# A change to a kernel

A Trainium2 kernel in raw Bass. Each change is traced through the code before it is run; then its result is given, and at the end why.

## The inputs

From the reference program:

~~~python
D_MODEL = 1024
BATCH = 1
SEQ = 512
DEPTH = 2
CHUNK = 64
N_MIXERS = 2
FOX_HEADS = 8
FOX_HEAD_DIM = D_MODEL // FOX_HEADS
Q_BLOCK = 128
RET_HEADS = 4
RET_QK_DIM = D_MODEL // RET_HEADS
RET_V_DIM = 2 * D_MODEL // RET_HEADS
D_FF = -(-8 * D_MODEL // (3 * 256)) * 256
ROPE_BASE = 10000.0
EPS = 1e-6
N_FOX_LAYERS = (DEPTH + 1) // 2
N_RET_LAYERS = DEPTH // 2
N_NSA_LAYERS = (DEPTH + N_MIXERS - 1) // N_MIXERS
N_DIFF_LAYERS = DEPTH // N_MIXERS
REL_BUCKETS = 32
REL_MAX_DIST = 128
N_BIAS_MAPS = 16
NSA_HEADS = 16
NSA_GROUPS = 4
NSA_HPG = NSA_HEADS // NSA_GROUPS
NSA_HEAD_DIM = D_MODEL // NSA_HEADS
NSA_WIDTH = NSA_HEADS * NSA_HEAD_DIM
NSA_KV = NSA_GROUPS * NSA_HEAD_DIM
CMP_BLOCK = 32
CMP_STRIDE = 16
CMP_HIDDEN = 2 * NSA_HEAD_DIM
SEL_BLOCK = 64
SEL_TOPK = 8
WINDOW = 512
NSA_QBLOCK = 64
NSA_SPLIT_SIZES = [NSA_WIDTH] + [NSA_KV] * 6 + [3 * NSA_HEADS, NSA_WIDTH]
NSA_IN = sum(NSA_SPLIT_SIZES)
DIFF_HEADS = 8
DIFF_HALF = D_MODEL // (2 * DIFF_HEADS)
def setup_inputs(seed=0):
    out = dict(first_inputs(seed))
    for name, value in second_inputs(seed + 1).items():
        if name != "x":
            out[name + "_2"] = value
    return out
def setup_inputs(seed=0):
    import zlib
    import numpy as np
    out = dict(_drawn_inputs(seed))
    spreads = {}
    factors = {}
    for name, (base, spread) in spreads.items():
        noise = np.random.default_rng([zlib.crc32(name.encode()), seed]).standard_normal(out[name].shape)
        drawn = base * np.exp(spread * noise) if base else spread * noise
        out[name] = __import__('jax').numpy.asarray(drawn.astype(out[name].dtype))
    for name, factor in factors.items():
        out[name] = (out[name] * factor).astype(out[name].dtype)
    return out
~~~

## The kernel

This version passes the check below. Parts that the changes do not touch are left out, as marked.

~~~python
import math
from contextlib import ExitStack
import numpy as np
import concourse.bass as bass
from concourse import mybir
F32 = mybir.dt.float32
F32R = mybir.dt.float32r
ACT = mybir.ActivationFunctionType
ALU = mybir.AluOpType
AX = mybir.AxisListType
S = 512
D = 1024
FF = 2816
EPS = 1e-6
NEG = -1e30
BIG = 3e38
LAMBDA_INIT = 0.8 - 0.6 * math.exp(-0.3)
BUCKET_STARTS = (16, 19, 21, 24, 27, 31, 35, 40, 46, 52, 59, 67, 77, 87, 99, 113)
def bucket(lag):
    if lag < 16:
        return lag
    return 15 + sum(lag >= b for b in BUCKET_STARTS)
# ... lines 23 to 40 left out
    seen = (p[:, None] // 64) <= (t[None, :] // 64)
# ... lines 42 to 50 left out
    def __init__(self, sem, step=1):
        self.sem, self.step, self.value = sem, step, 0
    def up(self):
        self.value += self.step
        return (self.sem, self.value)
class Queue:
    def __init__(self, engine, sem):
        self.engine = engine
        self.done = Counter(sem)
        self.waited = {}
        self.last = None
    def wait(self, *tokens):
        for t in tokens:
            if t is None:
                continue
            if isinstance(t, list):
                self.wait(*t)
                continue
            sem, value = t
            if self.waited.get(id(sem), 0) >= value:
                continue
            self.waited[id(sem)] = value
            self.engine.wait_ge(sem, value)
    def do(self, fn, *tokens):
        self.wait(*tokens)
        tok = self.done.up()
        fn(self.engine).then_inc(tok[0], 1)
        self.last = tok
        return tok
    def quiet(self, fn, *tokens):
        self.wait(*tokens)
        fn(self.engine)
    def dma(self, fn, counter, *tokens):
        self.wait(*tokens)
        tok = counter.up()
        fn(self.engine).then_inc(tok[0], 16)
        return tok
class Ring:
    def __init__(self, bufs):
        self.bufs = bufs
        self.free = [[] for _ in bufs]
        self.n = 0
    def take(self):
        i = self.n % len(self.bufs)
        self.n += 1
        return i, self.bufs[i], self.free[i]
def build(nc, I, C, out, scratch):
    ctx = ExitStack()
    with ctx:
        names = [0]
        def sem(name):
            return ctx.enter_context(nc.semaphore(name))
        def alloc(stack, name, shape, dt=F32):
            names[0] += 1
            return stack.enter_context(nc.sbuf_tensor(f"{name}_{names[0]}", shape, dt))
        pe, act, dve = Queue(nc.tensor, sem("s_pe")), Queue(nc.scalar, sem("s_act")), Queue(nc.vector, sem("s_dve"))
        pool, sp = Queue(nc.gpsimd, sem("s_pool")), Queue(nc.sync, sem("s_sp"))
        def everyone():
            return [q.last for q in (pe, act, dve, pool) if q.last]
        bank = [ctx.enter_context(nc.psum_tensor(f"bank{i}", [128, 512], F32)) for i in range(8)]
        bank_free = [[] for _ in range(8)]
        X = alloc(ctx, "x", [128, 4, D])
# ... lines 113 to 123 left out
        def load(dst, src, *tokens):
            c = misc_sems[misc_n[0] % len(misc_sems)]
            misc_n[0] += 1
            return pool.dma(lambda e: e.dma_start(dst, src), c, (c.sem, c.value) if c.value else None, *tokens)
        raw_sem = [Counter(sem(f"s_raw{i}"), 16) for i in range(4)]
        raw_ring, hl_ring = Ring(raws), Ring(hls)
        specs = []
        def tiles(w, r0, nk, c0, nc_):
            return w[r0:r0 + nk * 128, c0:c0 + nc_].rearrange("(t p) n -> p t n", p=128)
        def plan(name, r0, nk, cols):
            specs.append((name, r0, nk, cols))
        W = {
# ... lines 136 to 139 left out
        def block8(name, cols):
            nk = 1024 // sum(n for _, n in cols)
            for r0 in range(0, D, nk * 128):
                plan(name, r0, nk, cols)
        FFG = [(0, 256)] + [(256 + g * 512, 512) for g in range(5)]
        def plan_ffn(i):
            def gu(g):
                c0, n = FFG[g]
                block8(f"ffi{i}", [(c0, n)])
                block8(f"ffi{i}", [(FF + c0, n)])
            def o(g):
                c0, n = FFG[g]
                for half in range(2):
                    for r0 in range(c0, c0 + n, 256):
                        plan(f"ffo{i}", r0, 2, [(half * 512, 512)])
# ... lines 155 to 219 left out
        def mm(dst, lhsT, rhs, start, stop):
            return lambda e: e.matmul(dst, lhsT, rhs, start=start, stop=stop)
        def product(mode, n_rows, banks, operand, ready, width, evacuate):
# ... lines 223 to 227 left out
            while k0 < n_rows:
                j, wh, wl, nk, wtok = hl_done.pop(cursor["use"])
                cursor["use"] += 1
                first, last = k0 == 0, k0 + nk == n_rows
                for o in range(n_out):
                    if first:
                        pe.wait(bank_free[banks[o]])
                    pe.wait(wtok)
                    for k in range(nk):
# ... lines 237 to 247 left out
                        for q, (x, y) in enumerate(parts):
                            start = first and k == 0 and q == 0
                            stop = last and k == nk - 1 and q == 2
                            fn = mm(dst, x, y, start, stop)
                            if stop or (k == nk - 1 and q == 2 and o == n_out - 1):
# ... lines 253 to 255 left out
                            else:
                                pe.quiet(fn)
                    if last:
                        bank_free[banks[o]] = evacuate(o, bank[banks[o]], t)
                k0 += nk
                split_next()
        late = []
        def turn_late(last=3):
            while late and late[0][0] <= last:
                late.pop(0)[1]()
        held = []
        def release():
            if held:
                j, t = held.pop(0)
                hl_ring.free[j] = [t]
                split_next()
# ... lines 272 to 309 left out
        def swap_banks():
            flip[0] ^= 1
        def banks4():
            flip[0] ^= 1
            return [0, 1, 2, 3] if flip[0] else [4, 5, 6, 7]
        def ht(k):
            return HTh[:, k, :], HTl[:, k, :]
        def project(mode, width, evacuate, operand=ht, ready=ht_ready):
            product(mode, 8, banks4(), operand, ready, width, evacuate)
# ... lines 319 to 351 left out
        def project_by_tile(evacuate, operand=ht, ready=ht_ready):
            product_by_tile([(4, banks4(), evacuate)], operand, ready)
        def rstd(cells, ss, scale, *tokens):
            v, r, a, out_ = cells
            t = dve.do(lambda e: e.tensor_scalar(v, ss, scale, EPS, ALU.mult, ALU.add), *tokens)
            t = act.do(lambda e: e.activation(a, v, ACT.Sqrt), t)
            t = dve.do(lambda e: e.reciprocal(r, a), t)
            t = dve.do(lambda e: e.tensor_tensor(a, r, r, ALU.mult), t)
            t = dve.do(lambda e: e.scalar_tensor_tensor(out=a, in0=a, scalar=-0.5, in1=v, op0=ALU.mult, op1=ALU.mult), t)
            t = dve.do(lambda e: e.scalar_tensor_tensor(out=out_, in0=a, scalar=1.5, in1=r, op0=ALU.add, op1=ALU.mult), t)
            return out_, t
        class Rows:
            def __init__(self, stack, gain_row, fetch=load):
                self.gain = alloc(stack, "gain", [128, D])
                self.junk = alloc(stack, "junk", [128, 512])
                self.cells = alloc(stack, "cells", [128, 4, 8])
                self.phase = everyone()
                t = fetch(self.gain[:, :], gain_row.partition_broadcast(128), self.phase)
                if fetch is load:
                    self.t_gain = pool.do(lambda e: e.tensor_scalar(self.gain[:, :], self.gain[:, :], -0.5, None, ALU.mult), t)
                else:
                    self.t_gain = act.do(lambda e: e.activation(self.gain[:, :], self.gain[:, :], ACT.Copy, scale=-0.5), t)
                self.sums = [[] for _ in range(4)]
                self.t_junk = list(self.phase)
            def squares(self, t, src, *tokens):
                if src.shape[-1] == D:
                    self.squares(t, src[:, 0:512], *tokens)
                    return self.squares(t, src[:, 512:D], *tokens)
                c = len(self.sums[t])
                tok = act.do(lambda e: e.activation(self.junk[:, :], src, ACT.Square, scale=1 / 32, accum_out=self.cells[:, t, c:c + 1]),
                             self.t_junk, *tokens)
                self.t_junk = [tok]
                self.sums[t].append(tok)
                return tok
            def root(self, t):
                v, a, r, n, o = (self.cells[:, t, c:c + 1] for c in range(2, 7))
                m0, m1 = self.cells[:, t, 0:1], self.cells[:, t, 1:2]
                t = dve.do(lambda e: e.scalar_tensor_tensor(out=v, in0=m0, scalar=EPS, in1=m1, op0=ALU.add, op1=ALU.add),
                           self.sums[t])
                t = act.do(lambda e: e.activation(a, v, ACT.Sqrt), t)
                t = dve.do(lambda e: e.reciprocal(r, a), t)
                t = dve.do(lambda e: e.scalar_tensor_tensor(out=n, in0=r, scalar=r, in1=v, op0=ALU.mult, op1=ALU.mult), t)
                t = dve.do(lambda e: e.scalar_tensor_tensor(out=o, in0=n, scalar=3.0, in1=r, op0=ALU.subtract, op1=ALU.mult), t)
                return o, t
        class IntoHT(Rows):
            def __init__(self, stack, gain_row, fetch=load):
                super().__init__(stack, gain_row, fetch)
                self.t_xn = {}
            def scale(self, t):
                r, tr = self.root(t)
                b = xn[t % 2]
                self.t_xn[t] = dve.do(lambda e: e.scalar_tensor_tensor(
                    out=b[:, :], in0=X[:, t, :], scalar=r, in1=self.gain[:, :],
                    op0=ALU.mult, op1=ALU.mult), tr, self.t_gain, x_ready[t], xn_free[t % 2])
# ... lines 406 to 424 left out
            def turn(t):
                norm.turn(t, [t, t + 4], stop[t])
# ... lines 427 to 458 left out
        def add_and_square(norm):
            def first(half, t, ps, tok):
                free = add_to_x(half)(t, ps, tok)
                norm.squares(t, X[:, t, half * 512:half * 512 + 512], free)
                return free
            return first
        def add_to_x(half):
            def evac(t, ps, tok):
                xs = X[:, t, half * 512:half * 512 + 512]
                d = dve.do(lambda e: e.tensor_tensor(xs, xs, ps[:, :], ALU.add), tok, x_ready[t])
                x_ready[t] = [d]
                return [d]
            return evac
        def pair(ps_ap, h_ap, l_ap, *tokens):
            t1 = act.do(lambda e: e.activation(h_ap, ps_ap, ACT.Copy), *tokens)
            t2 = dve.do(lambda e: e.tensor_tensor(l_ap, ps_ap, h_ap.bitcast(F32), ALU.subtract), t1, *tokens)
            return [t1, t2]
        def lag_bias(buf, row, first, n):
            return bass.AP(tensor=buf[:, :].tensor, offset=first, ap=[[row, 128], [-1, n]])
        def softmax_rows(items, trows, seconds, s_banks, t_banks, phase):
# ... lines 479 to 508 left out
            def stage_weigh(n):
                state[n] = (state[n], items[n]["weigh"](state[n]))
            def stage_join(n):
                parts, tok = state[n]
                if "join" in items[n]:
                    tok = items[n]["join"](parts, tok)
                for m, (ti, si, *_) in enumerate(parts):
                    small_free[si] = [tok]
                    if m == 1:
                        rows[1].free[ti] = [tok]
                state[n] = (parts, tok)
# ... lines 520 to 539 left out
            N = len(items)
# ... lines 541 to 553 left out
        SM = 12
        smalls = alloc(ctx, "smalls", [128, SM, 4])
        def ffn(i, make_closing, extra=None):
            with ExitStack() as stack:
# ... lines 558 to 569 left out
                    def evac_gate(f, ps, tok):
                        t = act.do(lambda e: e.activation(sg[:, f, :], ps[:, :], ACT.Silu), tok, sg_free[f])
                        sig[f] = t
                        return [t]
                    def evac_up(f, ps, tok):
                        t = dve.do(lambda e: e.tensor_tensor(pr[:, f, :], ps[:, :], sg[:, f, :], ALU.mult),
                                   tok, sig[f], pr_free[f])
                        sg_free[f] = [t]
                        h = act.do(lambda e: e.activation(ah[g % 2][:, f, :], pr[:, f, :], ACT.Copy), t, a_free[g % 2])
                        l = dve.do(lambda e: e.tensor_tensor(al[g % 2][:, f, :], pr[:, f, :],
                                                             ah[g % 2][:, f, :].bitcast(F32), ALU.subtract), h)
                        pr_free[f] = [l]
                        a_ready.setdefault(g, []).append([[h, l]] * 4)
                        return [t]
                    project_by_half(evac_gate) if g == 0 else project("F", n, evac_gate)
                    project("F", n, evac_up)
                def down(g, evac):
                    operand = lambda k: (ah[g % 2][:, k, :], al[g % 2][:, k, :])
                    if g == 5:
                        product_by_tile([(2, banks4(), evac(0)), (2, banks4(), evac(1))], operand, a_ready[g])
                        return
                    for half in range(2):
                        product("T", FFG[g][1] // 128, banks4(), operand, a_ready[g], 512, evac(half))
                    a_free[g % 2] = [pe.last]
                close = make_closing(stack)
                gate(0)
# ... lines 596 to 602 left out
        def down_from_ht(evac, operand=ht, ready=ht_ready):
            project("T", 512, evac(0), operand, ready)
            project_by_tile(evac(1), operand, ready)
        def to_norm(stack, gain_row, weights_first=False):
            norm = IntoHT(stack, gain_row)
            return closing(norm, add_and_square(norm), None, weights_first)
        t_scr = [None]
        def bias_rows(stack):
# ... lines 611 to 613 left out
            phase = everyone()
            ones_t = pool.do(lambda e: e.memset(tab[32:33, :], 1.0), phase)
            t_tab = load(tab[0:32, :], I["rel_bias_table_2"], phase)
            t_oh = load(oh[:, :], C["c_bucket"], phase)
            def products():
                rv_t = []
                for half in range(2):
                    hs = slice(half * 512, half * 512 + 512)
                    b = banks4()[3]
                    pe.wait(bank_free[b], ones_t, t_tab, t_oh)
                    t = pe.do(lambda e: e.matmul(bank[b][0:16, :], tab[:, :], oh[:, hs], start=True, stop=True))
                    d = dve.do(lambda e: e.tensor_copy(rv[:, hs], bank[b][0:16, :]), t, phase)
                    bank_free[b] = [d]
                    rv_t.append(d)
                t_scr[0] = load(scratch, rv[:, :], rv_t)
# ... lines 629 to 632 left out
        def load_x(t):
            c = Counter(sem(f"s_x{t}"), 16)
            x_ready[t] = [sp.dma(lambda e: e.dma_start(X[:, t, :], x_rows[:, t, :]), c)]
# ... lines 636 to 655 left out
        with ExitStack() as stack:
            qT = alloc(stack, "qT", [128, 8, S])
            kT = alloc(stack, "kT", [128, 8, S])
            V = alloc(stack, "V", [128, 4, D])
# ... lines 660 to 672 left out
            def evac_f(f, ps, tok):
                z, u, lg, c = lf[:, 0, :], lf[:, 1, :], lf[:, 2, :], lf[:, 3, :]
                d = dve.do(lambda e: e.tensor_scalar(z, ps[0:8, :], bf[:, 0:1], None, ALU.add), tok, t_bf, phase)
                a = act.do(lambda e: e.activation(u, z, ACT.Abs), d)
                a = act.do(lambda e: e.activation(u, u, ACT.Exp, scale=-1.0), a)
                a = act.do(lambda e: e.activation(u, u, ACT.Ln, bias=1.0), a)
                g = dve.do(lambda e: e.scalar_tensor_tensor(out=lg, in0=z, scalar=0.0, in1=u, op0=ALU.min,
                                                            op1=ALU.subtract), a)
                o = dve.do(lambda e: e.memset(z, 1.0), g)
                t_f.append(dve.do(lambda e: e.tensor_tensor_scan(c, z, lg, 0.0, ALU.mult, ALU.add), o))
                return [d]
# ... lines 684 to 699 left out
            def evac_q(base):
                def evac(f, ps, tok):
                    t = act.do(lambda e: e.activation(qT[:, base + f, :], ps[:, :], ACT.Copy, scale=128 ** -0.5), tok, phase)
                    q_ready[base + f] = t
                    return [t]
                return evac
            def evac_k(base):
                def evac(f, ps, tok):
                    t = dve.do(lambda e: e.tensor_copy(kT[:, base + f, :], ps[:, :]), tok, phase)
                    k_ready[base + f] = t
                    return [t]
                return evac
            def evac_v(half):
                def evac(t, ps, tok):
                    d = dve.do(lambda e: e.tensor_copy(V[:, t, half * 512:half * 512 + 512], ps[:, :]), tok, phase)
                    v_ready.append(d)
                    return [d]
                return evac
            def head_prepare(h):
                j = h % 2
                a = [dve.do(lambda e: e.tensor_copy(Rc[j][r:r + 8, :], ident[r:r + 8, r + h:r + h + 1].to_broadcast([8, S])),
                            t_lr, t_id, lr_free[j]) for r in (0, 32)]
                c = [pool.do(lambda e: e.tensor_scalar(Lc[j][r:r + 8, :], ident[r:r + 8, r + h:r + h + 1].to_broadcast([8, S]),
                                                       -1.0, None, ALU.mult), t_lr, t_id, lr_free[j]) for r in (64, 96)]
                lr_tok[h] = a + c + t_lr
# ... lines 725 to 736 left out
            project("T", 512, evac_v(1))
            ht_done = [pe.last]
            p_free = [list(phase) for _ in range(3)]
            o_banks = [6, 7]
            def weigh_plain(parts):
                ti, si, buf, sm, te, width = parts[0]
                r = smalls[:, si, 2:3]
                t = dve.do(lambda e: e.reciprocal(r, sm), te)
                return dve.do(lambda e: e.tensor_scalar(buf, buf, r, None, ALU.mult), t, te)
            def fox_item(h, i):
                L = 128 * (i + 1)
                def scores(ps, free):
                    if i == 1 and h < 7:
                        head_prepare(h + 1)
                    pe.wait(free, q_ready[h], k_ready[h], lr_tok[h])
                    qs = slice(i * 128, i * 128 + 128)
                    pe.quiet(lambda e: e.matmul(ps[:, 0:L], qT[:, h, qs], kT[:, h, 0:L], start=True, stop=False))
                    t = pe.do(lambda e: e.matmul(ps[:, 0:L], Lc[h % 2][:, qs], Rc[h % 2][:, 0:L], start=False, stop=True))
                    if i == 3:
                        lr_free[h % 2] = [t]
                    return t
                s = (4 * h + i) % 3
                def dst():
                    return pT[s][:, 0:i + 1, :], p_free[s]
# ... lines 761 to 781 left out
        with ExitStack() as stack:
            V = alloc(stack, "Vr", [128, 4, 2048])
# ... lines 784 to 791 left out
            DT = alloc(sub, "DT", [128, 4, S])
# ... lines 793 to 800 left out
            def evac_rope(w, base):
                dst = qk[w]
                hold = {}
                def evac(f, ps, tok):
# ... lines 805 to 813 left out
                    a1 = dve.do(lambda e: e.tensor_tensor(dst[:, n, :], ps[:, :], cos, ALU.mult), tok, t_cs, phase)
                    g0 = pool.do(lambda e: e.tensor_tensor(dst[:, n - 1, :], dst[:, n - 1, :], tb[:, 1, :], ALU.subtract), a0, s1)
                    g1 = pool.do(lambda e: e.tensor_tensor(dst[:, n, :], dst[:, n, :], tb[:, 0, :], ALU.add), a1, s0)
                    tmp_ring.free[ti] = [g0, g1]
                    qk_ready[w][n - 1], qk_ready[w][n] = g0, g1
# ... lines 819 to 821 left out
            def evac_rv(h):
                def evac(t, ps, tok):
                    d = act.do(lambda e: e.activation(V[:, t, h * 512:h * 512 + 512], ps[:, :], ACT.Copy), tok, phase)
                    v_ready[h].append(d)
                    return [d]
                return evac
# ... lines 828 to 830 left out
                for w in range(2):
                    project("F", 512, evac_rope(w, half * 4))
                project("T", 512, evac_rv(1 + half))
            project("T", 512, evac_rv(3))
            p_free = [list(phase), xn_free[0] + xn_free[1]]
            y_ready = {}
            def ret_scores(h):
                toks = []
                pT = pTs[h % 2]
                for j in range(4):
                    n = 512 - 128 * j
                    pe.wait(bank_free[j], qk_ready[0][2 * h], qk_ready[0][2 * h + 1], qk_ready[1][2 * h], qk_ready[1][2 * h + 1])
                    for k in range(2):
                        (pe.do if k else pe.quiet)(lambda e, k=k: e.matmul(
                            bank[j][:, 0:n], qk[1][:, 2 * h + k, j * 128:j * 128 + 128],
                            qk[0][:, 2 * h + k, j * 128:], start=k == 0, stop=k == 1))
                    d = dve.do(lambda e: e.tensor_tensor(
                        pT[j][:, j * 128:], bank[j][:, 0:n], DT[:, h, 0:n], ALU.mult), pe.last, t_dt, p_free[h % 2])
                    bank_free[j] = [d]
                    toks.append(d)
                return toks
            def normalise(h, i, tok):
                m = h * 4 + i
                mean, var = mv[:, m, 0:1], mv[:, m, 1:2]
                a = dve.do(lambda e: e.bn_stats(bst[:, m, :], bank[4 + i][:, :]), tok, phase)
                a = dve.do(lambda e: e.bn_aggr(mv[:, m, :], bst[:, m, :]), a, phase)
                r, tr = rstd([vcell[:, c, m:m + 1] for c in range(4)], var, 1.0, a)
                nm = vcell[:, 4, m:m + 1]
                tn = dve.do(lambda e: e.scalar_tensor_tensor(out=nm, in0=mean, scalar=-1.0, in1=r, op0=ALU.mult, op1=ALU.mult),
                            tr, a)
                d = act.do(lambda e: e.activation(V[:, i, h * 512:h * 512 + 512], bank[4 + i][:, :], ACT.Identity,
                                                  bias=nm, scale=r), tn, tr, tok, pe.last)
                bank_free[4 + i] = [d]
                y_ready[(h, i)] = d
            ahead = ret_scores(0)
            for h in range(4):
                pT, p_tok = pTs[h % 2], ahead
                if h < 3:
                    ahead = ret_scores(h + 1)
                for i in (3, 2, 1, 0):
                    bi = 4 + i
                    pe.wait(bank_free[bi], v_ready[h])
                    for j in range(i + 1):
                        pe.wait(p_tok[j])
                        f = (lambda e, i=i, j=j, bi=bi, h=h, pT=pT: e.matmul(
                            bank[bi][:, :], pT[j][:, i * 128:i * 128 + 128], V[:, j, h * 512:h * 512 + 512],
                            start=j == 0, stop=j == i))
                        (pe.do if j == i else pe.quiet)(f)
                    normalise(h, i, pe.last)
                p_free[h % 2] = [pe.last]
            sub.close()
            flip[0] = 0
            for k in range(2):
                xn_free[k] = everyone()
            def evac_g(h):
                def evac(t, ps, tok):
                    ti, tb, free = tmp_ring.take()
                    a = act.do(lambda e: e.activation(tb[:, 0, :], ps[:, :], ACT.Silu), tok, free)
                    ys = V[:, t, h * 512:h * 512 + 512]
                    d = dve.do(lambda e: e.tensor_tensor(ys, ys, tb[:, 0, :], ALU.mult), a, y_ready[(h, t)])
                    tmp_ring.free[ti] = [d]
                    y_ready[(h, t)] = d
                    return [a]
                return evac
            for h in range(4):
                project("T", 512, evac_g(h))
            half_free = [[pe.last], [pe.last]]
            def turn(g):
                base = (g % 2) * 4
                b = banks4()
                for t in range(4):
                    bi = b[t]
                    pe.wait(bank_free[bi], y_ready[(g, t)])
                    for k in range(4):
                        fn = lambda e: e.transpose(bank[bi][:, k * 128:k * 128 + 128],
                                                   V[:, t, g * 512 + k * 128:g * 512 + k * 128 + 128], ident[:, :])
                        tt = pe.do(fn) if k == 3 else pe.quiet(fn)
                    pv = bank[bi][:, :].rearrange("p (k c) -> p k c", k=4)
                    ks, ts = slice(base, base + 4), slice(t * 128, t * 128 + 128)
                    bank_free[bi] = pair(pv, HTh[:, ks, ts], HTl[:, ks, ts], tt, half_free[g % 2])
                    for k in range(4):
                        ht_ready[base + k][t] = bank_free[bi]
            close = to_norm(stack, I["norm_ffn"][1])
            def out_group(g):
                base = (g % 2) * 4
                operand, ready = lambda k: ht(base + k), ht_ready[base:base + 4]
                if g == 3:
                    product_by_tile([(2, banks4(), close(0)), (2, banks4(), close(1))], operand, ready)
                    return
                for half in range(2):
                    product("T", 4, banks4(), operand, ready, 512, add_to_x(half))
                half_free[g % 2] = [pe.last]
            turn(0)
            for g in range(4):
                if g < 3:
                    turn(g + 1)
                out_group(g)
        def last_norm(stack):
            fin, norm = Rows(stack, I["final_norm"]), IntoHT(stack, I["norm_pre_2"][0])
            def between(t):
                r, tr = fin.root(t)
                x_ready[t] = [dve.do(lambda e: e.scalar_tensor_tensor(
                    out=X[:, t, :], in0=X[:, t, :], scalar=r, in1=fin.gain[:, :], op0=ALU.mult, op1=ALU.mult),
                    tr, fin.t_gain, x_ready[t])]
                norm.squares(t, X[:, t, :], x_ready[t])
            return closing(norm, add_and_square(fin), between)
        ffn(1, last_norm)
        def post_norm(gain_row, pre_row, operand=ht, ready=ht_ready):
            with ExitStack() as stack:
                post = Rows(stack, gain_row)
                Y = alloc(stack, "Y", [128, 4, D])
                norm = IntoHT(stack, pre_row) if pre_row is not None else None
                def first(half, t, ps, tok):
                    q = post.squares(t, ps[:, :], tok)
                    d = dve.do(lambda e: e.tensor_tensor(Y[:, t, half * 512:half * 512 + 512], ps[:, :],
                                                         post.gain[:, half * 512:half * 512 + 512], ALU.mult),
                               q, tok, post.t_gain, post.phase)
                    y_tok[t].append(d)
                    return [q, d]
                def between(t):
                    r, tr = post.root(t)
                    x_ready[t] = [dve.do(lambda e: e.scalar_tensor_tensor(
                        out=X[:, t, :], in0=Y[:, t, :], scalar=r, in1=X[:, t, :], op0=ALU.mult, op1=ALU.add),
                        tr, y_tok[t], x_ready[t])]
                    if norm:
                        norm.squares(t, X[:, t, :], x_ready[t])
                y_tok = [[] for _ in range(4)]
                if norm:
                    down_from_ht(closing(norm, first, between), operand, ready)
                    return
                def last(half):
                    def ev(t, ps, tok):
                        free = first(half, t, ps, tok)
                        if half:
                            between(t)
                            store(t)
                        return free
                    return ev
                down_from_ht(last, operand, ready)
        hold = ExitStack()
        Q0 = alloc(hold, "qn", [128, 8, S], F32R)
        def query(h):
            return Q0[:, h, :] if h < 8 else (HTh if h < 12 else HTl)[:, h % 4, :]
        def attended(t):
            return (HTh[:, 4 + t, :], HTl[:, 4 + t, :]) if t < 4 else (Q0[:, 2 * t - 8, :], Q0[:, 2 * t - 7, :])
        o_ready = [None] * 8
        with ExitStack() as stack:
            ks = alloc(stack, "ks", [128, 4, S], F32R)
            kw = alloc(stack, "kw", [128, 4, S], F32R)
            kl = [alloc(stack, "kl", [128, 2, S], F32R) for _ in range(2)]
            V = alloc(stack, "vn", [128, 4, S])
            Z = alloc(stack, "zn", [128, 8, S])
            kcmp = alloc(stack, "kcmp", [128, 4, 32], F32R)
            kcml = alloc(stack, "kcml", [128, 4, 32], F32R)
            vcmp = alloc(stack, "vcmp", [31, 4, 64])
            gate = alloc(stack, "gate", [128, 4, 48])
            anyc = alloc(stack, "anyc", [128, 4])
            BTs = [alloc(stack, "bt", [128, 896]) for _ in range(2)]
            phase = everyone()
            t_any = load(anyc[:, :], C["c_any"], phase)
            bt_free = [list(phase), list(phase)]
            bt_tok = {}
            def load_bt(h):
                src = bass.AP(tensor=scratch.tensor, offset=scratch.offset + h * 1024, ap=[[1, 128], [1, 896]])
                bt_tok[h] = load(BTs[h % 2][:, :], src, bt_free[h % 2], t_scr[0])
            load_bt(0)
            sub = ExitStack()
            kvc = [alloc(sub, "kvc", [128, 5, S]) for _ in range(2)]
            w2 = alloc(sub, "w2", [128, 2, 128])
            pev = alloc(sub, "pev", [128, 2])
            per = Z[0:32, 5, 0:128].rearrange("p (w n) -> p w n", w=2)
            gtf = Z[0:48, 7, :]
            hid = Z[:, 6, 0:248].rearrange("p (w n) -> p w n", w=2)
            t_gtf = []
            def evac_gate(f, ps, tok):
                t_gtf.append(act.do(lambda e: e.activation(gtf, ps[0:48, :], ACT.Sigmoid), tok, phase))
                return list(t_gtf)
            q_ready = [None] * 8
            part_free = [[], []]
            def evac_nq(base):
                def evac(f, ps, tok):
                    tile, b = base + f, f % 2
                    r = 64 * (tile // 2 % 2)
                    hi, lo = (x[:, b * S:b * S + S] for x in xn)
                    a = act.do(lambda e: e.activation(hi.bitcast(F32R), ps[:, :], ACT.Copy, scale=0.125), tok, part_free[b])
                    d = dve.do(lambda e: e.scalar_tensor_tensor(out=lo, in0=ps[:, :], scalar=0.125, in1=hi, op0=ALU.mult,
                                                                op1=ALU.subtract), a, tok, part_free[b])
                    toks = []
                    for par in range(2):
                        dst = query(2 * tile + par)
                        src = slice(64 * par, 64 * par + 64)
                        toks.append(act.do(lambda e: e.activation(dst[r:r + 64, :], hi[src, :], ACT.Copy), a, tok, phase))
                        toks.append(dve.do(lambda e: e.tensor_copy(dst[64 - r:128 - r, :], lo[src, :]), d, tok, phase))
                    part_free[b] = toks
                    q_ready[tile] = toks
                    return [a, d]
                return evac
            t_kvc = [[], []]
            t_pad = []
            for w in range(2):
                t_pad.append(dve.do(lambda e: e.memset(kvc[w][64:128, 0:4, 511:512], 0.0), phase))
                t_pad.append(dve.do(lambda e: e.memset(kvc[w][:, 4, :], 0.0), phase))
            def evac_c(f, ps, tok):
                w = f // 2
                toks = []
                for g2 in range(2):
                    g = 2 * (f % 2) + g2
                    src = ps[64 * g2:64 * g2 + 64, :]
                    toks.append(act.do(lambda e, src=src, g=g: e.activation(kvc[w][0:64, g, :], src, ACT.Copy), tok, phase))
                for g2 in range(2):
                    g = 2 * (f % 2) + g2
                    src = ps[64 * g2:64 * g2 + 64, 1:512]
                    toks.append(dve.do(lambda e, src=src, g=g: e.tensor_copy(kvc[w][64:128, g, 0:511], src), tok, phase, toks[:2]))
                t_kvc[w] += toks
                return toks
            k_ready = {}
            def evac_sw(f, ps, tok):
                w = f // 2
                dst, toks = (ks, kw)[w], []
                for g2 in range(2):
                    g, own, other = 2 * (f % 2) + g2, slice(64 * g2, 64 * g2 + 64), slice(64 - 64 * g2, 128 - 64 * g2)
                    a = act.do(lambda e: e.activation(dst[own, g, :], ps[own, :], ACT.Copy), tok, phase)
                    d = dve.do(lambda e: e.tensor_tensor(kl[w][own, f % 2, :], ps[own, :], dst[own, g, :].bitcast(F32),
                                                         ALU.subtract), a, tok, phase)
                    c = dve.do(lambda e: e.tensor_copy(dst[other, g, :], dst[own, g, :].bitcast(F32)), a, phase)
                    toks += [a, d, c]
                    k_ready[(w, g)] = [a, d, c]
                return toks
            v_ready = []
            def evac_nv(t, ps, tok):
                d = dve.do(lambda e: e.tensor_copy(V[:, t, :], ps[:, :]), tok, phase)
                v_ready.append(d)
                return [d]
            z_ready = [None] * 8
            def evac_z(base, dst, extra):
                def evac(f, ps, tok):
                    t = act.do(lambda e: e.activation(dst[:, base + f, :], ps[:, :], ACT.Silu), tok, extra)
                    z_ready[base + f] = t
                    return [t]
                return evac
            t_row = [load(per[:, 0, :], I["nsa_cmp_pe_k_2"][0], phase), load(per[:, 1, :], I["nsa_cmp_pe_v_2"][0], phase)]
            t_w1, t_w2 = [], []
            for w, n in enumerate("kv"):
                t_w2.append([load(w2[:, w, c * 64:c * 64 + 64], I[f"nsa_cmp_w2_{n}_2"][0], phase) for c in range(2)])
            def load_w1(n, *tokens):
                src = I[f"nsa_cmp_w1_{n}_2"][0].rearrange("(t p) n -> p t n", p=128)
                t_w1.append([load(xn[c][:, :].rearrange("p (t n) -> p t n", t=8), src[:, 8 * c:8 * c + 8, :], *tokens)
                             for c in range(2)])
            t_pe = []
            def position_rows():
                b = banks4()[0]
                pe.wait(bank_free[b], t_row)
                for w in range(2):
                    t = pe.do(lambda e: e.transpose(bank[b][0:64, w * 32:w * 32 + 32], per[:, w, :], ident[0:32, 0:32]))
                for w in range(2):
                    src = bank[b][0:64, w * 32:w * 32 + 32]
                    t_pe.append(dve.do(lambda e: e.tensor_copy(kvc[w][0:64, 4, 0:32], src), t, t_pad))
                    t_pe.append(dve.do(lambda e: e.tensor_copy(kvc[w][64:128, 4, 0:31], src[:, 1:32]), t, t_pad))
                bank_free[b] = list(t_pe)
            def hidden(w):
                b = banks4()[0]
                pe.wait(bank_free[b], t_w1[w], t_pe, t_kvc[w], t_pad)
                for t in range(16):
                    fn = (lambda e: e.matmul(bank[b][:, 0:155].rearrange("p (g c) -> p g c", g=5), xn[t // 8][:, t % 8 * 128:t % 8 * 128 + 128],
                                             kvc[w][:, :, 2 * t:2 * t + 481:16], start=t == 0, stop=t == 15))
                    tt = pe.do(fn) if t == 15 else pe.quiet(fn)
                c1 = dve.do(lambda e: e.tensor_copy(pev[:, w:w + 1], bank[b][:, 124:125]), tt, phase)
                a = act.do(lambda e: e.activation(hid[:, w, :], bank[b][:, 0:124], ACT.Silu, bias=pev[:, w:w + 1]), c1, tt, phase)
                bank_free[b] = [a]
                return a
            project_by_tile(evac_nv)
            load_w1("k", xn_free[0], xn_free[1])
            project("F", 512, evac_c)
            position_rows()
            project("F", 512, evac_sw)
            hid_t = [hidden(0)]
            load_w1("v", pe.last)
            project("F", 48, evac_gate)
            project("F", 512, evac_z(0, Z, phase))
            hid_t.append(hidden(1))
            b = banks4()[0]
            pe.wait(bank_free[b], t_gtf)
            for t in range(4):
                fn = lambda e, t=t: e.transpose(bank[b][:, t * 48:t * 48 + 48], gtf[:, t * 128:t * 128 + 128], ident[0:48, 0:48])
                tt = pe.do(fn) if t == 3 else pe.quiet(fn)
            t_gate = dve.do(lambda e: e.tensor_copy(gate[:, :, :], bank[b][:, 0:192].rearrange("p (t n) -> p t n", t=4)), tt, phase)
            bank_free[b] = [t_gate]
            t_gate = dve.do(lambda e: e.tensor_tensor(gate[:, :, 0:48:3], gate[:, :, 0:48:3],
                                                      anyc[:, :].unsqueeze(2).to_broadcast([128, 4, 16]), ALU.mult), t_gate, t_any)
            b = banks4()[0]
            pe.wait(bank_free[b], hid_t, t_w2)
            t = pe.do(lambda e: e.matmul(bank[b][:, 0:124], w2[:, 0, :], hid[:, 0, :], start=True, stop=True))
            nought = [dve.do(lambda e: e.memset(x[:, :, 31:32].bitcast(F32), 0.0), phase) for x in (kcmp, kcml)]
            bank_free[b] = pair(bank[b][:, 0:124].rearrange("p (g c) -> p g c", g=4), kcmp[:, :, 0:31], kcml[:, :, 0:31], t, phase)
            t_kc = nought + bank_free[b]
            b2 = banks4()[0]
            pe.wait(bank_free[b2])
            for g in range(4):
                t = pe.do(lambda e, g=g: e.matmul(bank[b2][0:31, g * 64:g * 64 + 64], hid[:, 1, g * 31:g * 31 + 31],
                                                  w2[:, 1, 0:64], start=True, stop=True))
            t_vc = dve.do(lambda e: e.tensor_copy(vcmp[:, :, :], bank[b2][0:31, 0:256].rearrange("p (g n) -> p g n", g=4)), t, phase)
            bank_free[b2] = [t_vc]
            project("F", 512, evac_z(4, Z, phase))
            part_free = [xn_free[0] + xn_free[1] + [pe.last] + t_gtf + hid_t] * 2
            project("F", 512, evac_nq(0))
            project("F", 512, evac_nq(4))
            ht_done = [pe.last]
            sub_last = everyone()
            for k in range(2):
                xn_free[k] = list(sub_last)
            sub.close()
            pT = [alloc(stack, "pTn", [128, 4, 128]) for _ in range(3)]
            trows = [alloc(stack, "trn", [128, S]) for _ in range(2)]
            pcT = alloc(stack, "pcT", [31, S])
            sc = [alloc(stack, "sc", [128, 4, 31]) for _ in range(2)]
            scs = [alloc(stack, "scs", [128, 4, 4]) for _ in range(2)]
            phase = sub_last
            p_free = [list(phase) for _ in range(3)]
            o_banks = [6, 7]
            sc_free = [list(phase), list(phase)]
            cmp_state = {}
            def cmp_scores(h):
                g = h // 4
                rows = slice(64 * (g % 2), 64 * (g % 2) + 64)
                bi = 3
                pe.wait(bank_free[bi], q_ready[h // 2], t_kc)
                for i in range(4):
                    qs, dst = slice(i * 128, i * 128 + 128), bank[bi][:, i * 32:i * 32 + 32]
                    pe.quiet(mm(dst, query(h)[:, qs], kcmp[:, g, :], True, False))
                    fn = mm(dst, query(h)[rows, qs], kcml[rows, g, :], False, True)
                    t = pe.do(fn) if i == 3 else pe.quiet(fn)
                x, y = sc[h % 2], scs[h % 2]
                bt = BTs[h % 2]
                bias = bass.AP(tensor=bt[:, :].tensor, offset=480, ap=[[896, 128], [128, 4], [-16, 31]])
                d = dve.do(lambda e: e.tensor_tensor(x[:, :, :], bank[bi][:, 0:128].rearrange("p (i c) -> p i c", i=4)[:, :, 0:31],
                                                     bias, ALU.add), t, bt_tok[h], sc_free[h % 2])
                bank_free[bi] = [d]
                d = dve.do(lambda e: e.tensor_reduce(y[:, :, 0], x[:, :, :], AX.X, ALU.max), d, sc_free[h % 2])
                d = pool.do(lambda e: e.tensor_tensor(x[:, :, :], x[:, :, :], y[:, :, 0:1].to_broadcast([128, 4, 31]), ALU.subtract), d)
                a = act.do(lambda e: e.activation(x[:, :, :], x[:, :, :], ACT.Exp), d)
                cmp_state[h] = a
            def cmp_weigh(h):
                x, y = sc[h % 2], scs[h % 2]
                a = cmp_state[h]
                d = dve.do(lambda e: e.tensor_reduce(y[:, :, 1], x[:, :, :], AX.X, ALU.add), a)
                d = dve.do(lambda e: e.reciprocal(y[:, :, 2], y[:, :, 1]), d)
                d = pool.do(lambda e: e.tensor_tensor(y[:, :, 2], y[:, :, 2], gate[:, :, 3 * h], ALU.mult), d, t_gate)
                d = pool.do(lambda e: e.tensor_tensor(x[:, :, :], x[:, :, :], y[:, :, 2:3].to_broadcast([128, 4, 31]), ALU.mult), d, a)
                cmp_state[h] = d
            def cmp_turn(h):
                x = sc[h % 2]
                bi = t_cmp_bank
                pe.wait(bank_free[bi], cmp_state[h])
                for i in range(4):
                    fn = lambda e, i=i: e.transpose(bank[bi][0:31, i * 128:i * 128 + 128], x[:, i, :], ident[:, :])
                    t = pe.do(fn) if i == 3 else pe.quiet(fn)
                sc_free[h % 2] = [t]
                a = act.do(lambda e: e.activation(pcT[:, :], bank[bi][0:31, :], ACT.Copy), t, pc_free)
                bank_free[bi] = [a]
                cmp_state[h] = a
            t_cmp_bank = 3
            pc_free = list(phase)
            def nsa_item(h, br, i):
                g, par, tile = h // 4, h % 2, h // 2
                rows = slice(64 * par, 64 * par + 64)
                L = 128 * (i + 1)
                kk = (ks, kw)[br]
                ob = o_banks[tile % 2]
                oo = bank[ob][rows, :]
                def scores(ps, free):
                    if br == 0 and i == 0:
                        cmp_scores(h)
                    if br == 0 and i == 1 and h + 1 < 16:
                        load_bt(h + 1)
                    if br == 0 and i == 2:
                        cmp_weigh(h)
                    pe.wait(free, q_ready[tile], k_ready[(br, g)])
                    qs, low = slice(i * 128, i * 128 + 128), slice(64 * (g % 2), 64 * (g % 2) + 64)
                    pe.quiet(mm(ps[:, 0:L], query(h)[:, qs], kk[:, g, 0:L], True, False))
                    return pe.do(mm(ps[:, 0:L], query(h)[low, qs], kl[br][low, g // 2, 0:L], False, True))
                def weigh(parts):
                    ti, si, buf, sm, te, width = parts[0]
                    r = smalls[:, si, 2:3]
                    if br == 1 and i == 3:
                        bt_free[h % 2] = [te]
                    t = dve.do(lambda e: e.reciprocal(r, sm), te)
                    return (pool if i < 2 else dve).do(lambda e: e.tensor_scalar(
                        buf, buf, r, gate[:, i, 3 * h + 1 + br:3 * h + 2 + br], ALU.mult, ALU.mult), t, te, t_gate)
                s = (8 * h + 4 * br + i) % 3
                def dst():
                    return pT[s][:, 0:i + 1, :], p_free[s]
                def after(te):
                    if br == 0 and i == 0:
                        pe.wait(bank_free[ob], v_ready)
                    pe.wait(te)
                    for j in range(i + 1):
                        fn = lambda e, j=j: e.matmul(bank[ob][rows, i * 128:i * 128 + 128],
                                                     V[:, j, br * 256 + g * 64:br * 256 + g * 64 + 64], pT[s][:, j, :],
                                                     start=(br == 0 and i == 0 and j == 0), stop=False,
                                                     skip_group_check=True)
                        t = pe.do(fn) if j == i else pe.quiet(fn)
                    p_free[s] = [t]
                    if br == 1 and i == 3:
# ... lines 1234 to 1237 left out
                        if par == 1:
# ... lines 1239 to 1243 left out
                            h1 = act.do(lambda e: e.activation(oh, pr[:, :], ACT.Copy), d, t, ht_done)
                            l1 = pool.do(lambda e: e.tensor_tensor(ol, pr[:, :], oh.bitcast(F32), ALU.subtract), h1, d, t, ht_done)
                            tag[:] = [l1]
                            o_ready[tile] = [[h1, l1]] * 4
# ... lines 1248 to 1257 left out
        with ExitStack() as stack:
            qT = alloc(stack, "qd", [128, 8, S])
            kT = alloc(stack, "kd", [128, 8, S])
            V = alloc(stack, "vd", [128, 4, D])
            Z = alloc(stack, "zd", [128, 8, S])
# ... lines 1263 to 1277 left out
            def evac_dq(base):
                def evac(f, ps, tok):
                    t = act.do(lambda e: e.activation(qT[:, base + f, :], ps[:, :], ACT.Copy, scale=0.125), tok, phase)
                    q_ready[base + f] = t
                    return [t]
                return evac
            def evac_dk(base):
                def evac(f, ps, tok):
                    t = dve.do(lambda e: e.tensor_copy(kT[:, base + f, :], ps[:, :]), tok, phase)
                    k_ready[base + f] = t
                    return [t]
                return evac
            def evac_dv(half):
                def evac(t, ps, tok):
                    d = dve.do(lambda e: e.tensor_copy(V[:, t, half * 512:half * 512 + 512], ps[:, :]), tok, phase)
                    v_ready.append(d)
                    return [d]
                return evac
# ... lines 1296 to 1318 left out
            project("F", 512, evac_dk(4))
            ht_done = [pe.last]
            bt_free = [list(phase) for _ in range(4)]
            bt_tok = {}
            def load_bt2(h):
                for m in range(2):
                    n = 2 * h + m
                    src = bass.AP(tensor=scratch.tensor, offset=scratch.offset + n * 1024 + 384, ap=[[1, 128], [1, 512]])
                    bt_tok[n] = load(BTs[n % 4][:, :], src, bt_free[n % 4])
# ... lines 1328 to 1330 left out
            def diff_item(h, i):
                L = 128 * (i + 1)
# ... lines 1333 to 1335 left out
                    def scores(ps, free):
                        if i == 0 and m == 0:
                            if h == 0:
                                load_bt2(0)
                        if i == 1 and m == 0 and h + 1 < 8:
                            load_bt2(h + 1)
                        pe.wait(free, q_ready[h], k_ready[h])
                        return pe.do(lambda e: e.matmul(ps[:, 0:L], qT[rows, h, i * 128:i * 128 + 128], kT[rows, h, 0:L],
                                                        start=True, stop=True))
                    n = 2 * h + m
                    return (L, scores, lag_bias(BTs[n % 4], 512, 127 + 128 * i, L), lambda: bt_tok[n])
                def weigh(parts):
                    (t0, s0, b0, sm0, e0, w0), (t1, s1, b1, sm1, e1, w1_) = parts
                    r0, r1 = smalls[:, s0, 2:3], smalls[:, s1, 2:3]
                    if i == 3:
                        bt_free[2 * h % 4], bt_free[(2 * h + 1) % 4] = [e0], [e1]
                    a0 = dve.do(lambda e: e.reciprocal(r0, sm0), e0)
                    a1 = dve.do(lambda e: e.reciprocal(r1, sm1), e1)
                    c = (dve if i == 3 else pool).do(lambda e: e.tensor_scalar(b0, b0, r0, None, ALU.mult), a0, e0)
                    return [c, pool.do(lambda e: e.tensor_scalar(r1, r1, lam[:, 4:5], None, ALU.mult), a1, t_lam)]
                def join(parts, tok):
                    (t0, s0, b0, sm0, e0, w0), (t1, s1, b1, sm1, e1, w1_) = parts
                    r1 = smalls[:, s1, 2:3]
                    return dve.do(lambda e: e.scalar_tensor_tensor(out=b0, in0=b1, scalar=r1, in1=b0, op0=ALU.mult, op1=ALU.add),
                                  tok, e0, e1)
                s = (4 * h + i) % 3
                def dst():
                    return pT[s][:, 0:i + 1, :], p_free[s]
# ... lines 1364 to 1392 left out
            pr = [sqb, trows[1]]
            pr_free = [[r_ for r_ in sq_free], [pe.last]]
            for k in range(8):
                bi = k
# ... lines 1397 to 1412 left out
        def store(t):
            sp.dma(lambda e: e.dma_start(out_rows[:, t, :], X[:, t, :]), outs, x_ready[t])
# ... lines 1415 to 1417 left out
NAMES = [
# ... lines 1419 to 1423 left out
def kernel(**inputs):
# ... lines 1425 to 1427 left out
    arrays, I, C = {}, {}, {}
    for name in NAMES:
        a = np.ascontiguousarray(inputs[name])
        arrays[f"in_{name}"] = a
        I[name] = nc.dram_tensor(f"in_{name}", a.shape, mybir.dt.from_np(a.dtype), kind="ExternalInput").ap()
    for name, a in constants().items():
        arrays[name] = a
        C[name] = nc.dram_tensor(name, a.shape, mybir.dt.from_np(a.dtype), kind="ExternalInput").ap()
    out = nc.dram_tensor("out_0", (1, S, D), F32, kind="ExternalOutput").ap()
    scratch = nc.dram_tensor("bias_by_lag", [16, 1024], F32, kind="Internal").ap()
# ... lines 1438 to 1441 left out
~~~

## The check

Each version is built for the chip and then run in the instruction-level simulator with its race detector on. The run must end, and the outputs must be finite and agree with the reference within bounds. A version can fail by a data race, a semaphore race, a deadlock, NaN or inf, wrong values, a read of memory that it has not written, or a refusal by the build. The simulator fills memory that was never written with NaN and refuses most reads of bytes that still belong to an earlier tile.

## Change 1, to the kernel above

~~~diff
--- before.py
+++ after.py
@@ -1028,8 +1028,8 @@
             t_kvc = [[], []]
             t_pad = []
             for w in range(2):
-                t_pad.append(dve.do(lambda e: e.memset(kvc[w][64:128, 0:4, 511:512], 0.0), phase))
-                t_pad.append(dve.do(lambda e: e.memset(kvc[w][:, 4, :], 0.0), phase))
+                t_pad.append(pool.do(lambda e: e.memset(kvc[w][64:128, 0:4, 511:512], 0.0), phase))
+                t_pad.append(pool.do(lambda e: e.memset(kvc[w][:, 4, :], 0.0), phase))
             def evac_c(f, ps, tok):
                 w = f // 2
                 toks = []
~~~

### Trace

1. The diff has one hunk, inside `for w in range(2)`. Two memsets move from `dve` to `pool`: `kvc[w][64:128, 0:4, 511:512]` and `kvc[w][:, 4, :]`, for w = 0 and 1. The four tokens in `t_pad` now count on `s_pool` instead of `s_dve`. Shapes, values and the `phase` wait stay as they were. No PSUM bank is touched.

2. Legality. `kvc[w]` is `alloc(sub, "kvc", [128, 5, S])`, an F32 tensor in SBUF. The Trainium skill, "GPSIMD Engine Reference", lists `memset` among this engine's operations and bars only PSUM. The start partitions are 64 (64 partitions) and 0 (128 partitions). The operands are plain F32, with no bitcast.

3. Earlier owners of the bytes. `phase = everyone()` holds the last token of pe, act, dve and pool. `pool.do(..., phase)` waits on all four, as `dve.do` did. The pool token in `phase` was issued before these memsets, so the self-wait on `s_pool` can be met.

4. Neighbours on the pool queue. Before: `load(anyc...)` and `load_bt(0)`. These wait on `phase`, `t_scr[0]` and their own counters, all issued earlier in program order. After: the `t_row` and `t_w2` loads, then `load_w1("k", ...)`. The memsets wait only on `phase`, so no cycle forms. With `s_pool` at P beforehand, the tokens are P+1 to P+4. Only `pool.do` increments it; DMAs increment their own counters.

5. Memset against memset. Per partition the row is 5 × 512 = 2560 elements. The first memset writes elements 511, 1023, 1535 and 2047 on partitions 64..127. The second writes 2048..2559 on all partitions. They are disjoint, and `kvc[0]` and `kvc[1]` are separate tensors. The same skill page warns that consecutive Pool instructions are no barrier between cores. That warning concerns reading another core's writes, and these memsets read nothing.

6. Did `evac_c` rely on sharing the DVE queue with the memsets? It waits on `tok, phase, toks[:2]` and never on `t_pad`, so it is now unordered against them. Its footprints:
- ACT writes `kvc[w][0:64, g, :]`: partitions 0..63, g in 0..3.
- DVE writes `kvc[w][64:128, g, 0:511]`: partitions 64..127, columns 0..510.
- f=0 gives w=0, g=0,1. f=1 gives w=0, g=2,3. f=2 gives w=1, g=0,1. f=3 gives w=1, g=2,3.

The ACT writes lie on other partitions than the first memset and end at element 2047, below the second. The DVE writes cover 0..510, 512..1022, 1024..1534 and 1536..2046. The first memset's elements 511, 1023, 1535 and 2047 fall exactly in the gaps. The spans interleave, since 511..2047 encloses g = 1..3, but no byte is written by both. There is no write-write conflict.

7. `position_rows` overwrites part of the second memset: `kvc[w][0:64, 4, 0:32]` and `kvc[w][64:128, 4, 0:31]`. Is the zero fill finished first? Both copies are issued as `dve.do(..., t, t_pad)`. `Queue.wait` opens the list and emits `wait_ge(s_pool, P+1)` up to `P+4` on DVE. A value is skipped only if DVE has already waited for at least that value, which implies the same completion. The copies follow the fill on every schedule.

8. The reader, `hidden(w)`, runs `pe.wait(bank_free[b], t_w1[w], t_pe, t_kvc[w], t_pad)` before its matmuls. It reads `kvc[w][:, :, 2*t:2*t+481:16]`, 31 columns per group:
- t=0: columns 0..480.
- t=8: columns 16..496.
- t=15: columns 30..510.

All five groups are read, on all 128 partitions. Groups 0..3 come from `evac_c` through `t_kvc[w]`. Group 4 comes from the memset plus `t_pe`. Column 511 is never read. PE now waits on `s_pool` up to P+4, so the fill is covered.

9. Were other orderings carried by the old tokens? A PE wait on the DVE `t_pad` tokens also implied the earlier DVE work. Those memsets came straight after `phase`, with no DVE instruction in between. The new tokens imply `phase` too, because pool waited on it. DVE loses an early wait on `phase`, but `evac_nv`, `evac_c` and `evac_sw` each pass `phase` themselves.

10. Release. `sub_last = everyone()` includes `pool.last`, now P+4 or later. The tensors allocated after `sub.close()` wait on `phase = sub_last`. The bodies of `product`, `product_by_tile` and `split_next` are partly left out; the printed lines show none of them touching `kvc`.

11. Forecast. Every overlapping writer and every reader waits on `t_pad` explicitly, and the values written are unchanged. The riskiest access is the pool memset of column 511, running beside the unordered DVE copies in `evac_c`. The slice `kvc[w][64:128, g, 0:511]` closes it by stopping one column short. The version is expected to pass.

Verdict before the run: it passes the check (chance of passing: 90 in 100).

### Result

The version failed with a data race.

~~~text
RaceCondition: Serialization hazard (Pool instruction with Q7 core 0 writing SBUF partitions 64-79 then Pool instruction with Q7 core 4 writing SBUF partitions 64-79): the earlier instruction is Pool instruction #60 and engine Pool is only synchronized with Pool instructions through #57 when the current instruction issues; two Q7 cores both reading, or both writing, the same 16 SBUF partitions at the same time can corrupt data and hang the Pool engine (seen on trn2 hardware). Make the Pool engine wait for the earlier instruction's completion before it issues the current one.
Earlier instruction:
I-11705 :  PL Memset out=[dt.float32@kvc_96_set+164351:[[2560, 64], [512, 4]]] mode=Const constant=0  update:S[s_pool]++1
Current instruction:
I-11706 :  PL Memset out=[dt.float32@kvc_96_set+2048:[[2560, 128], [1, 512]]] mode=Const constant=0  update:S[s_pool]++1
~~~

## Trying a fix

The message names two Pool memsets. The earlier, #60, fills kvc[w][64:128, 0:4, 511:512]; the current one fills kvc[w][:, 4, :]. Q7 cores count from the operand's start partition, so core 0 serves partitions 64-79 in the first and core 4 serves them in the second. Both wait only on phase, and Pool is synchronized only through #57 when the second issues. Disjoint bytes do not help, as the hazard is two cores on the same 16 partitions. Moving both lines from dve to pool set it off. The same slip recurs when the loop reaches w = 1: the full fill of kvc[0] is followed by the fill of kvc[1] that starts at 64. A repair can make Pool wait for each previous memset. The growing t_pad, passed to both calls, covers all three boundaries.

~~~diff
--- before.py
+++ after.py
@@ -1029,6 +1029,6 @@
             t_pad = []
             for w in range(2):
-                t_pad.append(pool.do(lambda e: e.memset(kvc[w][64:128, 0:4, 511:512], 0.0), phase))
-                t_pad.append(pool.do(lambda e: e.memset(kvc[w][:, 4, :], 0.0), phase))
+                t_pad.append(pool.do(lambda e: e.memset(kvc[w][64:128, 0:4, 511:512], 0.0), phase, t_pad))
+                t_pad.append(pool.do(lambda e: e.memset(kvc[w][:, 4, :], 0.0), phase, t_pad))
             def evac_c(f, ps, tok):
                 w = f // 2
~~~

t_pad is read before each append, so the four memsets wait for none, P+1, P+2 and P+3 on s_pool. Every wait names a completed predecessor's token, so no cycle forms. The last fill starts at partition 0, as do the later printed Pool operations of cmp_scores and cmp_weigh. DVE and PE still wait for P+4. No count or allocation changes. The remaining risk is a Pool instruction in a left-out line, which seems small. Chance of passing: 92 in 100.

The patched version passed the check.

The pass confirms that ordering the four memsets among themselves satisfies the check; the patched version was not run on a chip. The patch cures the fault, because each memset now waits for the completion of the one before it. It gives up overlap among the four fills and keeps all of them on `pool`. The boundary between w = 0 and w = 1 was never tested alone, so the need for its wait is reasoned, not shown. The printed code shows no other place to mend.

## Why change 1 failed

The deciding rule comes from the message: two Q7 cores must not both write, or both read, the same 16 SBUF partitions at once. Here the bytes differed, and the check still refused the pair. Cores are counted from the operand's start partition. Before the change these memsets ran on `dve`, so no Q7 core took part in them. The message says that such a pair can corrupt data and hang the Pool engine, as seen on trn2.

The trace in hindsight. Step 5 examined the right pair and closed it wrongly: "That warning concerns reading another core's writes, and these memsets read nothing." That sentence fits the skill page's warning, but it does not clear the pair. The step assumed that disjoint bytes suffice between two Pool writers. It never asked which core serves each group of 16 partitions in each instruction.

The trace held the ingredients. Step 2 recorded "The start partitions are 64 (64 partitions) and 0 (128 partitions)". Step 4 recorded "The memsets wait only on `phase`".

Step 11's "Every overlapping writer and every reader waits on `t_pad` explicitly" holds only when overlap is counted in bytes. The memsets overlap in partitions and did not wait for each other, so its forecast was false. It also ranked the `evac_c` overlap as the riskiest access. The patched version leaves that overlap as it was and passes.

To carry over. When instructions move to the Pool queue, check each pair of Pool compute instructions that both write, or both read, overlapping SBUF partitions from different start partitions, whether or not they are neighbours and whether or not they use the same tensor. Disjoint bytes did not satisfy the race detector here, so look for a wait by Pool, before the later one issues, that implies the earlier one's completion.
